# A change to a kernel

A Trainium2 kernel in Tile for eight cores. Each change is traced through the code before it is run; then its result is given, and at the end why.

## The inputs

From the reference program:

~~~python
D_MODEL = 1024
BATCH = 1
SEQ = 2048
DEPTH = 1
HEAD_DIM = 64
D_MIX = D_MODEL
D_SB = D_MIX // 2
SB_HEADS = D_SB // HEAD_DIM
D_CONV = D_MIX // 4
CONV_GROUPS = D_CONV // HEAD_DIM
CONV_WIDTH = 3
D_POOL = D_MIX - D_SB - D_CONV
POOL_WINDOWS = (2, 4, 8, 16)
POOL_GROUPS = len(POOL_WINDOWS)
POOL_GROUP_DIM = D_POOL // POOL_GROUPS
D_IN = 3 * D_SB + 3 * D_CONV + D_POOL
SPLITS = (D_SB, 2 * D_SB, 3 * D_SB, 3 * D_SB + D_CONV, 3 * D_SB + 2 * D_CONV, 3 * D_SB + 3 * D_CONV)
D_FF = 4 * D_MODEL
Q_BLOCK = 128
DEEPNORM_ALPHA = (2 * DEPTH) ** 0.25
DEEPNORM_BETA = (8 * DEPTH) ** -0.25
LN_EPS = 1e-5
RMS_EPS = 1e-6
kernel_name = "hybrid_sb_attn_shortconv_pool_deepnorm"
_drawn_inputs = setup_float32
def setup_float32(seed: int = 0) -> dict:
    key = jax.random.key(0)
    ks = jax.random.split(key, 16)
    f32 = jnp.float32
    x = jax.random.normal(ks[0], (BATCH, SEQ, D_MODEL), f32)
    w_in = jax.random.normal(ks[1], (DEPTH, D_MODEL, D_IN), f32) * D_MODEL ** -0.5
    conv_w = jax.random.normal(ks[2], (DEPTH, CONV_WIDTH, D_CONV), f32) * CONV_WIDTH ** -0.5
    pool_w = jax.random.normal(ks[3], (DEPTH, POOL_GROUPS, POOL_GROUP_DIM, POOL_GROUP_DIM), f32) * POOL_GROUP_DIM ** -0.5
    pool_scale = 1.0 + 0.1 * jax.random.normal(ks[4], (DEPTH, D_POOL), f32)
    mix_norm_g = 1.0 + 0.02 * jax.random.normal(ks[5], (DEPTH, D_MIX), f32)
    w_o = jax.random.normal(ks[6], (DEPTH, D_MIX, D_MODEL), f32) * (D_MIX ** -0.5) * DEEPNORM_BETA
    ln1_g = 1.0 + 0.02 * jax.random.normal(ks[7], (DEPTH, D_MODEL), f32)
    ln1_b = 0.02 * jax.random.normal(ks[8], (DEPTH, D_MODEL), f32)
    w_up = jax.random.normal(ks[9], (DEPTH, D_MODEL, D_FF), f32) * D_MODEL ** -0.5
    w_down = jax.random.normal(ks[10], (DEPTH, D_FF, D_MODEL), f32) * (D_FF ** -0.5) * DEEPNORM_BETA
    ln2_g = 1.0 + 0.02 * jax.random.normal(ks[11], (DEPTH, D_MODEL), f32)
    ln2_b = 0.02 * jax.random.normal(ks[12], (DEPTH, D_MODEL), f32)
    return {"x": x, "w_in": w_in, "conv_w": conv_w, "pool_w": pool_w,
            "pool_scale": pool_scale, "mix_norm_g": mix_norm_g, "w_o": w_o,
            "ln1_g": ln1_g, "ln1_b": ln1_b, "w_up": w_up, "w_down": w_down,
            "ln2_g": ln2_g, "ln2_b": ln2_b}
def setup_float32(seed=0):
    import zlib
    import numpy as np
    out = dict(_drawn_inputs(seed))
    spreads = {}
    factors = {'mix_norm_g': 5.837, 'ln1_g': 2.741, 'ln1_b': 2.841, 'ln2_g': 2.829, 'ln2_b': 2.887}
    for name, (base, spread) in spreads.items():
        noise = np.random.default_rng([zlib.crc32(name.encode()), seed]).standard_normal(out[name].shape)
        drawn = base * np.exp(spread * noise) if base else spread * noise
        out[name] = __import__('jax').numpy.asarray(drawn.astype(out[name].dtype))
    for name, factor in factors.items():
        out[name] = (out[name] * factor).astype(out[name].dtype)
    return out
def setup_inputs():
    return {k: jnp.asarray(v).astype(jnp.bfloat16) for k, v in setup_float32(0).items()}
~~~

## The kernel

This version passes the check below.

~~~python
import numpy as np
import ml_dtypes
import concourse.bass as bass
from concourse import mybir
from concourse.kernels.custom_comms.mesh import (
    tile_mesh_allgather_device,
    tile_mesh_alltoall_device,
)
BF = mybir.dt.bfloat16
F16 = mybir.dt.float16
F32 = mybir.dt.float32
AF = mybir.ActivationFunctionType
ALU = mybir.AluOpType
AX = mybir.AxisListType
GROUPS = [list(range(8))]
ALPHA = 2.0 ** 0.25
LN_EPS = 1e-5
RMS_EPS = 1e-6
WINS = (2, 4, 8, 16)
def input_shard_spec():
    return {}
def _consts():
    s = np.arange(128)
    ident = np.eye(128)
    mask = np.where(s[:, None] >= s[None, :], -30000.0, 0.0)
    g2 = np.zeros((128, 2))
    g2[:64, 0] = 1.0 / 64
    g2[64:, 1] = 1.0 / 64
    sel = np.zeros((128, 8, 128))
    for hb in range(8):
        for ch in range(128):
            sel[hb * 2 + ch // 64, hb, ch] = 1.0
    cb = np.concatenate([ident, mask, g2, sel.reshape(128, 1024)], 1).astype(ml_dtypes.bfloat16)
    negt = np.where(s[:, None] >= s[None, :], -1.0, 0.0)
    pat = np.zeros((128, 16, 16))
    for j in range(16):
        pat[:, j, :j] = -1.0
    ch_ = np.concatenate([negt, pat.reshape(128, 256)], 1).astype(np.float16)
    invw = np.zeros((128, 2))
    corr = np.ones((128, 2, 8, 16))
    for b in range(2):
        for hf in range(2):
            w = WINS[2 * b + hf]
            invw[64 * hf:64 * hf + 64, b] = 1.0 / w
            for pos in range(16):
                corr[64 * hf:64 * hf + 64, b, 0, pos] = w / min(pos + 1, w)
    nh = np.full((128, 16), -0.5)
    cf = np.concatenate([invw, corr.reshape(128, 256), nh], 1).astype(np.float32)
    return cb, ch_, cf
def kernel(tc, ins, outs):
    nc = tc.nc
    out = outs[0]
    x = ins["x"][0]
    w_in = ins["w_in"][0].rearrange("(o p) e -> p o e", p=128)
    pid_sp = nc.sync.partition_id()
    pid_dve = nc.vector.partition_id()
    cb_np, ch_np, cf_np = _consts()
    cb_d = nc.inline_tensor(cb_np, name="const_bf")
    ch_d = nc.inline_tensor(ch_np, name="const_hf")
    cf_d = nc.inline_tensor(cf_np, name="const_fl")
    chain = [None]
    def act_ordered(inst):
        if chain[0] is not None:
            tc.add_manual_dep(
                inst.ins, chain[0].ins.name,
                mybir.DependencyInfo(mybir.DependencyClass.NoSync, mybir.DependencyReason.DATA),
                reason="activation table phase order")
        chain[0] = inst
    UB = 32768 + 33024
    with (
        tc.sbuf_pool(name="big", bufs=1) as big,
        tc.sbuf_pool(name="cst", bufs=1) as cst,
        tc.sbuf_pool(name="al", bufs=1) as al,
        tc.sbuf_pool(name="wk", bufs=2) as wk,
        tc.psum_pool(name="psz", bufs=2) as psz,
        tc.psum_pool(name="pso", bufs=2) as pso,
        tc.psum_pool(name="psm", bufs=2) as psm,
        tc.tile_pool(name="dr", bufs=1, space=bass.MemoryType.DRAM) as dr,
    ):
        xT = big.tile([128, 8, 2064], BF, name="xT", offset=32768)
        wconv = big.tile([128, 8, 1024], BF, name="wconv", offset=16384)
        L = [
            big.tile([128, 1280], F16, name="L0", offset=UB),
            big.tile([128, 4 * 512 + 1280], F16, name="L1", offset=UB + 2560),
            big.tile([128, 8 * 512 + 1280], F16, name="L2", offset=UB + 16384),
            big.tile([128, 12 * 512 + 1280], F16, name="L3", offset=UB + 32768),
        ]
        xl = big.tile([128, 8, 2, 144], BF, name="xl", offset=UB + 9216)
        QZ = big.tile([128, 2048], BF, name="QZ", offset=UB + 49152)
        KZ = big.tile([128, 2048], BF, name="KZ", offset=UB + 49152 + 4096)
        V = big.tile([128, 16, 64], BF, name="V", offset=UB + 49152 + 8192)
        wqkv = big.tile([128, 8, 192], BF, name="wqkv", offset=UB + 49152 + 10240)
        cb = cst.tile([128, 1282], BF, name="cb")
        chh = cst.tile([128, 384], F16, name="chh")
        cf32 = cst.tile([128, 274], F32, name="cf32")
        ident, mask, g2 = cb[:, 0:128], cb[:, 128:256], cb[:, 256:258]
        sel = cb[:, 258:1282].rearrange("p (a b) -> p a b", a=8)
        negt = chh[:, 0:128]
        pat = chh[:, 128:384].rearrange("p (a b) -> p a b", a=16)
        invw = cf32[:, 0:2]
        corr = cf32[:, 2:258].rearrange("p (b q) -> p b q", b=2)
        neghalf = cf32[:, 258:274]
        for k in range(3):
            nc.sync.dma_start(out=wqkv[:, :, 64 * k:64 * k + 64],
                              in_=w_in[:, :, bass.ds(pid_sp * 64 + 512 * k, 64)])
        for c in range(4):
            nc.sync.dma_start_transpose(out=xT[:, :, 16 + 512 * c:16 + 512 * c + 512],
                                        in_=x[512 * c:512 * c + 512, :])
            if c == 0:
                nc.sync.dma_start(out=cb[:], in_=cb_d[:])
                nc.sync.dma_start(out=chh[:], in_=ch_d[:])
        nc.sync.dma_start(out=cf32[:], in_=cf_d[:])
        nc.gpsimd.memset(xT[:, :, 0:16], 0.0)
        nc.gpsimd.memset(KZ[64:128, :], 0.0)
        wi_c = ins["w_in"][0].rearrange("(o p) e -> p o e", p=128)
        for o in range(2):
            nc.sync.dma_start(out=wconv[:, 4 * o:4 * o + 4, :], in_=wi_c[:, 4 * o:4 * o + 4, 1536:2560])
        pb = cst.tile([128, 30], BF, name="pb")
        pf = cst.tile([128, 30], F32, name="pf")
        gab = cst.tile([64, 1], BF, name="gab")
        gaf = cst.tile([64, 1], F32, name="gaf")
        with nc.allow_non_contiguous_dma(reason="per-partition parameters"):
            nc.sync.dma_start(out=gab[:], in_=ins["mix_norm_g"][0].rearrange("(p o) -> p o", o=1)[bass.ds(pid_sp * 64, 64), :])
            for b in range(2):
                nc.sync.dma_start(out=pb[:, 3 * b:3 * b + 3],
                                  in_=ins["conv_w"][0][:, 128 * b:128 * b + 128].rearrange("w p -> p w"))
            nc.sync.dma_start(out=pb[:, 6:8], in_=ins["pool_scale"][0].rearrange("(b p) -> p b", p=128))
            nc.sync.dma_start(out=pb[:, 8:12], in_=ins["mix_norm_g"][0][512:1024].rearrange("(b p) -> p b", p=128))
            nc.sync.dma_start(out=pb[:, 12:20], in_=ins["ln1_g"][0].rearrange("(b p) -> p b", p=128))
            nc.sync.dma_start(out=pb[:, 20:28], in_=ins["ln1_b"][0].rearrange("(b p) -> p b", p=128))
        nc.vector.memset(pb[:, 28:30], 0.0)
        nc.vector.tensor_copy(out=pf[:], in_=pb[:])
        nc.vector.tensor_copy(out=gaf[:], in_=gab[:])
        pw = cst.tile([128, 2, 128], BF, name="pw")
        nc.gpsimd.memset(pw[:], 0.0)
        for g in range(4):
            hf = g % 2
            nc.sync.dma_start(out=pw[64 * hf:64 * hf + 64, g // 2, 64 * hf:64 * hf + 64], in_=ins["pool_w"][0][g])
        woa = cst.tile([128, 4, 1024], BF, name="woa")
        woc = cst.tile([128, 4, 1024], BF, name="woc")
        wo_v = ins["w_o"][0][0:512, :].rearrange("(r k p) n -> r p k n", r=8, k=4)
        for r in range(8):
            nc.sync.dma_start(out=woa[16 * r:16 * r + 16, :, :], in_=wo_v[r])
        nc.sync.dma_start(out=woc[:], in_=ins["w_o"][0][512:1024, :].rearrange("(c p) n -> p c n", p=128))
        xr = cst.tile([128, 2, 1024], BF, name="xr")
        for h in range(2):
            nc.sync.dma_start(out=xr[:, h, :], in_=x[bass.ds(pid_sp * 128 + 1024 * h, 128), :])
        bc = cst.tile([128, 4, 1024], BF, name="bc")
        for i, nm in enumerate(("ln1_g", "ln1_b", "ln2_g", "ln2_b")):
            nc.sync.dma_start(out=bc[:, i, :], in_=ins[nm][0:1, :].to_broadcast([128, 1024]))
        wup = []
        wup_v = ins["w_up"][0].rearrange("(o p) f -> p o f", p=128)
        for q in range(4):
            t = big.tile([128, 8, 1024], BF, name=f"wup{q}", offset=16384 * q)
            for o in range(2):
                nc.sync.dma_start(out=t[:, 4 * o:4 * o + 4, :], in_=wup_v[:, 4 * o:4 * o + 4, 1024 * q:1024 * q + 1024])
            wup.append(t)
        def inproj(c):
            ps = psm.tile([128, 512], F32, name="mm")
            sl = slice(16 + 512 * c, 16 + 512 * c + 512)
            for d in range(8):
                nc.tensor.matmul(ps[:], lhsT=wqkv[:, d, 0:128], rhs=xT[:, d, sl], start=d == 0, stop=d == 7)
            cs = slice(512 * c, 512 * c + 512)
            nc.vector.tensor_scalar(out=QZ[:, cs], in0=ps[:], scalar1=0.125, scalar2=None, op0=ALU.mult)
            nc.vector.tensor_copy(out=KZ[0:64, cs], in_=ps[64:128, :])
            pv = psm.tile([128, 4, 64], F32, name="mm")
            for tb in range(4):
                for d in range(8):
                    nc.tensor.matmul(pv[:, tb, :], lhsT=xT[:, d, 16 + 512 * c + 128 * tb:16 + 512 * c + 128 * tb + 128],
                                     rhs=wqkv[:, d, 128:192], start=d == 0, stop=d == 7)
            nc.vector.tensor_copy(out=V[:, 4 * c:4 * c + 4, :], in_=pv[:])
        def groups(c):
            res = []
            off = 0
            for j in range(0, 4 * c, 2):
                res.append((off, 1024, [(j, 0, 512, 0), (j + 1, 0, 512, 512)]))
                off += 1024
            res.append((off, 1024, [(4 * c, 0, 512, 0), (4 * c + 1, 128, 384, 512), (4 * c + 3, 384, 128, 896)]))
            off += 1024
            res.append((off, 256, [(4 * c + 2, 256, 256, 0)]))
            return res
        def scores(z, c, part, last):
            j, t0, w, po = part
            diag = j >= 4 * c
            nc.tensor.matmul(z[:, po:po + w], lhsT=KZ[:, 128 * j:128 * j + 128],
                             rhs=QZ[:, 512 * c + t0:512 * c + 512], start=True, stop=True)
            if diag:
                nc.tensor.matmul(z[:, po:po + 128], lhsT=ident, rhs=mask, start=False, stop=True, skip_group_check=True)
        def phase1(c):
            for off, tot, parts in groups(c):
                z = psz.tile([128, 1024], F32, name="z")
                for part in parts:
                    scores(z, c, part, True)
                act_ordered(nc.scalar.activation(out=L[c][:, off:off + tot], in_=z[:, 0:tot], func=AF.Softplus))
        def phase2(c, snd):
            loc = {}
            for off, tot, parts in groups(c):
                for (j, t0, w, po) in parts:
                    loc[j] = (off + po, t0)
            car = psm.tile([128, 4, 16], F32, name="mm")
            for ii in range(4):
                i = 4 * c + ii
                for j in range(i + 1):
                    lo, t0 = loc[j]
                    lo = lo + 128 * ii - t0
                    nc.tensor.matmul(car[:, ii, :], lhsT=L[c][:, lo:lo + 128], rhs=pat[:, j, :],
                                     start=j == 0, stop=j == i)
            cfx = wk.tile([128, 4, 16], F32, name="cfx")
            act_ordered(nc.scalar.activation(out=cfx[:], in_=car[:], func=AF.Exp))
            acc = wk.tile([128, 4, 64], F32, name="acc")
            seen = set()
            for off, tot, parts in groups(c):
                z = psz.tile([128, 1024], F32, name="z")
                for part in parts:
                    j, t0, w, po = part
                    scores(z, c, part, False)
                    nc.tensor.matmul(z[:, po:po + w], lhsT=negt, rhs=L[c][:, off + po:off + po + w],
                                     start=False, stop=True, skip_group_check=True)
                at = wk.tile([128, 1024], BF, name="at", bufs=3)
                act_ordered(nc.scalar.activation(out=at[:, 0:tot], in_=z[:, 0:tot], func=AF.Exp))
                O = pso.tile([128, 8, 64], F32, name="O")
                idx = 0
                for (j, t0, w, po) in parts:
                    for ii in range(t0 // 128, 4):
                        lo = po + 128 * ii - t0
                        nc.tensor.matmul(O[:, idx, :], lhsT=at[:, lo:lo + 128], rhs=V[:, j, :], start=True, stop=True)
                        if ii not in seen:
                            seen.add(ii)
                            nc.vector.tensor_scalar(out=acc[:, ii, :], in0=O[:, idx, :], scalar1=cfx[:, ii, j:j + 1],
                                                    scalar2=None, op0=ALU.mult)
                        else:
                            nc.vector.scalar_tensor_tensor(out=acc[:, ii, :], in0=O[:, idx, :], scalar=cfx[:, ii, j:j + 1],
                                                           in1=acc[:, ii, :], op0=ALU.mult, op1=ALU.add)
                        idx += 1
            sq = wk.tile([128, 4, 64], F32, name="sq", bufs=1)
            nc.vector.tensor_tensor(out=sq[:], in0=acc[:], in1=acc[:], op=ALU.mult)
            ss = wk.tile([128, 4], F32, name="ss")
            nc.vector.tensor_reduce(out=ss[:], in_=sq[:], axis=AX.X, op=ALU.add)
            nc.vector.tensor_scalar(out=ss[:], in0=ss[:], scalar1=1.0 / 64, scalar2=RMS_EPS, op0=ALU.mult, op1=ALU.add)
            rs = wk.tile([128, 4], F32, name="rs")
            nc.gpsimd.tensor_tensor(out=rs[:], in0=ss[:], in1=neghalf[:, 0:4], op=ALU.pow)
            on = wk.tile([128, 4, 64], BF, name="on")
            nc.vector.tensor_tensor(out=on[:], in0=acc[:], in1=rs[:].unsqueeze(2).to_broadcast([128, 4, 64]), op=ALU.mult)
            pT = psm.tile([64, 4, 128], BF, name="mm")
            for ii in range(4):
                nc.tensor.transpose(pT[:, ii, :], on[:, ii, :], ident)
            s0 = 4 * (c % 2)
            nc.vector.tensor_scalar(out=snd[:, s0:s0 + 4, :], in0=pT[:], scalar1=gaf[:], scalar2=None, op0=ALU.mult)
        mixc = cst.tile([128, 4, 2, 128], BF, name="mixc")
        def convpool():
            for h in range(2):
                nc.vector.tensor_copy(out=xl[:, :, h, :], in_=xT[:, :, bass.ds(pid_dve * 128 + 1024 * h, 144)])
            def proj(blk):
                ps = psm.tile([128, 2, 144], F32, name="mm")
                for d in range(8):
                    nc.tensor.matmul(ps[:], lhsT=wconv[:, d, 128 * blk:128 * blk + 128],
                                     rhs=xl[:, d, :, :], start=d == 0, stop=d == 7)
                return ps
            ys = []
            for b in range(2):
                pc = proj(2 + b)
                cs_ = al.tile([128, 2, 144], F32, name="cs_", offset=8448)
                nc.vector.tensor_copy(out=cs_[:], in_=pc[:])
                ph = proj(4 + b)
                u = al.tile([128, 2, 144], F32, name="u", offset=6144)
                nc.vector.tensor_tensor(out=u[:], in0=cs_[:], in1=ph[:], op=ALU.mult)
                y = al.tile([128, 2, 128], F32, name="yc", offset=9600)
                nc.vector.tensor_scalar(out=y[:], in0=u[:, :, 14:142], scalar1=pf[:, 3 * b:3 * b + 1], scalar2=None, op0=ALU.mult)
                for tap in (1, 2):
                    nc.vector.scalar_tensor_tensor(out=y[:], in0=u[:, :, 14 + tap:142 + tap], scalar=pf[:, 3 * b + tap:3 * b + tap + 1],
                                                   in1=y[:], op0=ALU.mult, op1=ALU.add)
                pbg = proj(b)
                yb = al.tile([128, 2, 128], F32, name=f"yb{len(ys)}", offset=1024 * len(ys))
                nc.vector.tensor_tensor(out=yb[:], in0=y[:], in1=pbg[:, :, 16:144], op=ALU.mult)
                ys.append(yb)
            for b in range(2):
                pp = proj(6 + b)
                s1 = al.tile([128, 2, 144], F32, name="s1", offset=7296)
                nc.vector.tensor_copy(out=s1[:], in_=pp[:])
                lev = big.tile([128, 4, 2, 144], F32, name="lev", offset=UB + 16384 + 10752)
                prev = s1
                src = None
                nlev = 2 if b == 0 else 4
                start = 0
                pv_ap = s1[:]
                for li in range(nlev):
                    sh = 1 << li
                    start += sh
                    last = li == nlev - 1
                    ps_ = slice(64, 128) if last else slice(0, 128)
                    nc.vector.tensor_tensor(out=lev[ps_, li, :, start:144], in0=pv_ap[ps_, :, start:144],
                                            in1=pv_ap[ps_, :, start - sh:144 - sh], op=ALU.add)
                    pv_ap = lev[:, li, :, :]
                wsum = al.tile([128, 2, 128], F32, name="wsum", offset=10624)
                nc.vector.tensor_copy(out=wsum[0:64], in_=lev[0:64, nlev - 2, :, 16:144])
                nc.vector.tensor_copy(out=wsum[64:128], in_=lev[64:128, nlev - 1, :, 16:144])
                nc.vector.tensor_tensor(out=wsum[:, 0, 0:16], in0=wsum[:, 0, 0:16],
                                        in1=corr[:, b, bass.ds(pid_dve * 16, 16)], op=ALU.mult)
                pld = al.tile([128, 2, 128], BF, name="pld", offset=11648)
                nc.vector.scalar_tensor_tensor(out=pld[:], in0=wsum[:], scalar=invw[:, b:b + 1], in1=s1[:, :, 16:144],
                                               op0=ALU.mult, op1=ALU.subtract)
                py = psm.tile([128, 2, 128], F32, name="mm")
                nc.tensor.matmul(py[:], lhsT=pw[:, b, :], rhs=pld[:], start=True, stop=True)
                yb = al.tile([128, 2, 128], F32, name=f"yb{len(ys)}", offset=1024 * len(ys))
                nc.vector.tensor_scalar(out=yb[:], in0=py[:], scalar1=pf[:, 6 + b:7 + b], scalar2=None, op0=ALU.mult)
                ys.append(yb)
            st = psm.tile([128, 2, 4, 2], F32, name="mm")
            sqs = []
            for b in range(4):
                sqb = al.tile([128, 2, 128], BF, name=f"sqb{b}", offset=4096 + 512 * b)
                nc.gpsimd.tensor_tensor(out=sqb[:], in0=ys[b][:], in1=ys[b][:], op=ALU.mult)
                sqs.append(sqb)
            for h in range(2):
                for b in range(4):
                    nc.tensor.matmul(st[:, h, b, :], lhsT=sqs[b][:, h, :], rhs=g2, start=True, stop=True)
            ms = wk.tile([128, 16], F32, name="ms")
            nc.vector.tensor_scalar(out=ms[:], in0=st[:].rearrange("p a b c -> p (a b c)"), scalar1=RMS_EPS, scalar2=None, op0=ALU.add)
            rsf = wk.tile([128, 16], F32, name="rsf")
            nc.gpsimd.tensor_tensor(out=rsf[:], in0=ms[:], in1=neghalf, op=ALU.pow)
            rsb = wk.tile([128, 16], BF, name="rsb")
            nc.vector.tensor_copy(out=rsb[:], in_=rsf[:])
            pt = psm.tile([16, 128], BF, name="mm")
            nc.tensor.transpose(pt[:], rsb[:], ident)
            rT = wk.tile([16, 128], BF, name="rT")
            nc.vector.tensor_copy(out=rT[:], in_=pt[:])
            for h in range(2):
                pbc = psm.tile([128, 4, 128], F32, name="mm")
                for b in range(4):
                    nc.tensor.matmul(pbc[:, b, :], lhsT=sel[0:16, 4 * h + b, :], rhs=rT[:], start=True, stop=True)
                for b in range(4):
                    nc.vector.scalar_tensor_tensor(out=mixc[:, b, h, :], in0=ys[b][:, h, :], scalar=pf[:, 8 + b:9 + b],
                                                   in1=pbc[:, b, :], op0=ALU.mult, op1=ALU.mult)
        def rstd_of(mv):
            ve = wk.tile([128, 1], F32, name="ve")
            nc.vector.tensor_scalar(out=ve[:], in0=mv[:, 1:2], scalar1=LN_EPS, scalar2=None, op0=ALU.add)
            rr = wk.tile([128, 1], F32, name="rr")
            nc.gpsimd.tensor_tensor(out=rr[:], in0=ve[:], in1=neghalf[:, 0:1], op=ALU.pow)
            return rr
        def half_tail(h, mixa):
            pss = [psm.tile([128, 512], F32, name="mm") for _ in range(2)]
            for n in range(2):
                ns = slice(512 * n, 512 * n + 512)
                for k in range(8):
                    lhsT = mixc[:, k, h, :] if k < 4 else mixa[:, k - 4, :]
                    rhs = woc[:, k, ns] if k < 4 else woa[:, k - 4, ns]
                    nc.tensor.matmul(pss[n][:], lhsT=lhsT, rhs=rhs, start=k == 0, stop=k == 7)
            y = al.tile([128, 1024], F32, name="y", offset=8192)
            stt = wk.tile([128, 2, 6], F32, name="stt")
            for n in range(2):
                ns = slice(512 * n, 512 * n + 512)
                nc.vector.scalar_tensor_tensor(out=y[:, ns], in0=xr[:, h, ns], scalar=ALPHA, in1=pss[n][:], op0=ALU.mult, op1=ALU.add)
                nc.vector.bn_stats(out=stt[:, n, :], in_=y[:, ns])
            mv = wk.tile([128, 2], F32, name="mv")
            nc.vector.bn_aggr(out=mv[:], in_=stt[:])
            rr = rstd_of(mv)
            xn = wk.tile([128, 1024], BF, name="xn", bufs=1)
            nc.vector.tensor_scalar(out=xn[:], in0=y[:], scalar1=mv[:, 0:1], scalar2=rr[:], op0=ALU.subtract, op1=ALU.mult)
            px = psm.tile([128, 8, 128], BF, name="mm")
            for d in range(8):
                nc.tensor.transpose(px[:, d, :], xn[:, 128 * d:128 * d + 128], ident)
            x1T = wk.tile([128, 8, 128], BF, name="x1T", bufs=1)
            for d in range(8):
                if d % 2:
                    nc.scalar.activation(out=x1T[:, d, :], in_=px[:, d, :], func=AF.Identity,
                                         scale=pf[:, 12 + d:13 + d], bias=pf[:, 20 + d:21 + d])
                else:
                    nc.vector.tensor_scalar(out=x1T[:, d, :], in0=px[:, d, :], scalar1=pf[:, 12 + d:13 + d],
                                            scalar2=pf[:, 20 + d:21 + d], op0=ALU.mult, op1=ALU.add)
            nc.gpsimd.tensor_tensor(out=y[:], in0=xn[:], in1=bc[:, 0, :], op=ALU.mult)
            nc.gpsimd.tensor_tensor(out=y[:], in0=y[:], in1=bc[:, 1, :], op=ALU.add)
            resid = wk.tile([128, 1024], BF, name="resid", bufs=1)
            nc.gpsimd.tensor_scalar(out=resid[:], in0=y[:], scalar1=ALPHA, scalar2=None, op0=ALU.mult)
            hid = al.tile([128, 32, 128], BF, name="hid", offset=0)
            for f4 in range(8):
                pu = psm.tile([128, 4, 128], F32, name="mm")
                for f in range(4):
                    fb = 4 * f4 + f
                    wq = wup[fb // 8]
                    fo = 128 * (fb % 8)
                    for d in range(8):
                        nc.tensor.matmul(pu[:, f, :], lhsT=wq[:, d, fo:fo + 128], rhs=x1T[:, d, :], start=d == 0, stop=d == 7)
                rl = wk.tile([128, 4, 128], F32, name="rl")
                nc.scalar.activation(out=rl[:], in_=pu[:], func=AF.Relu)
                nc.vector.tensor_tensor(out=hid[:, 4 * f4:4 * f4 + 4, :], in0=rl[:], in1=rl[:], op=ALU.mult)
            pd = [psm.tile([128, 512], F32, name="mm") for _ in range(2)]
            for n in range(2):
                nc.tensor.matmul(pd[n][:], lhsT=ident, rhs=resid[:, 512 * n:512 * n + 512], start=True, stop=False)
            for fb in range(32):
                for n in range(2):
                    nc.tensor.matmul(pd[n][:], lhsT=hid[:, fb, :], rhs=wdn[fb // 8][:, fb % 8, 512 * n:512 * n + 512],
                                     start=False, stop=fb == 31)
            st2 = wk.tile([128, 2, 6], F32, name="stt")
            for n in range(2):
                nc.vector.bn_stats(out=st2[:, n, :], in_=pd[n][:])
            mv2 = wk.tile([128, 2], F32, name="mv")
            nc.vector.bn_aggr(out=mv2[:], in_=st2[:])
            rr2 = rstd_of(mv2)
            yo = wk.tile([128, 1024], BF, name="yo", bufs=1)
            for n in range(2):
                ns = slice(512 * n, 512 * n + 512)
                xn2 = wk.tile([128, 512], BF, name="xn2", bufs=1)
                nc.vector.tensor_scalar(out=xn2[:], in0=pd[n][:], scalar1=mv2[:, 0:1], scalar2=rr2[:], op0=ALU.subtract, op1=ALU.mult)
                nc.vector.tensor_tensor(out=xn2[:], in0=xn2[:], in1=bc[:, 2, ns], op=ALU.mult)
                nc.vector.tensor_tensor(out=yo[:, ns], in0=xn2[:], in1=bc[:, 3, ns], op=ALU.add)
            gat = dr.tile([8, 128, 1024], BF, name=f"gat{h}")
            tile_mesh_allgather_device(tc, gat[:], yo[:], "R p f -> S R p f", replica_groups=GROUPS)
            nc.sync.dma_start(out=out[0][1024 * h:1024 * h + 1024, :].rearrange("(r p) f -> r p f", r=8), in_=gat[:])
        snd = [cst.tile([64, 8, 128], BF, name=f"snd{h}") for h in range(2)]
        mixa = [cst.tile([128, 4, 128], BF, name=f"mixa{h}") for h in range(2)]
        def a2a(h):
            tile_mesh_alltoall_device(tc, mixa[h][:], snd[h][:], "R (k p) S t -> S (R p) k t",
                                      sizes={"k": 4}, replica_groups=GROUPS)
        inproj(0)
        phase1(0)
        inproj(1)
        phase1(1)
        inproj(2)
        inproj(3)
        phase2(0, snd[0])
        phase2(1, snd[0])
        a2a(0)
        convpool()
        phase1(2)
        phase1(3)
        phase2(2, snd[1])
        phase2(3, snd[1])
        a2a(1)
        wdn = []
        wdn_v = ins["w_down"][0].rearrange("(o p) f -> p o f", p=128)
        for q in range(4):
            t = big.tile([128, 8, 1024], BF, name=f"wdn{q}", offset=UB + 16384 * q)
            for o in range(2):
                nc.sync.dma_start(out=t[:, 4 * o:4 * o + 4, :], in_=wdn_v[:, 8 * q + 4 * o:8 * q + 4 * o + 4, :])
            wdn.append(t)
        half_tail(0, mixa[0])
        half_tail(1, mixa[1])
~~~

## The check

Each version is built for the chip and then run in the instruction-level simulator with its race detector on. The run must end, and the outputs must be finite and agree with the reference within bounds. A version can fail by a data race, a semaphore race, a deadlock, NaN or inf, wrong values, a read of memory that it has not written, or a refusal by the build. The simulator fills memory that was never written with NaN and refuses most reads of bytes that still belong to an earlier tile. Tile gives a tile its slot at its first write; tiles of one tag take their slots in the order in which the code first writes them, while other ready work may be reordered; a deadlock over slots is found when the kernel is built.

## Change 1, to the kernel above

~~~diff
--- before.py
+++ after.py
@@ -52,7 +52,6 @@
     out = outs[0]
     x = ins["x"][0]
     w_in = ins["w_in"][0].rearrange("(o p) e -> p o e", p=128)
-    pid_sp = nc.sync.partition_id()
     pid_dve = nc.vector.partition_id()
     cb_np, ch_np, cf_np = _consts()
     cb_d = nc.inline_tensor(cb_np, name="const_bf")
@@ -72,9 +71,7 @@
         tc.sbuf_pool(name="cst", bufs=1) as cst,
         tc.sbuf_pool(name="al", bufs=1) as al,
         tc.sbuf_pool(name="wk", bufs=2) as wk,
-        tc.psum_pool(name="psz", bufs=2) as psz,
-        tc.psum_pool(name="pso", bufs=2) as pso,
-        tc.psum_pool(name="psm", bufs=2) as psm,
+        tc.psum_pool(name="psm", bufs=1) as psm,
         tc.tile_pool(name="dr", bufs=1, space=bass.MemoryType.DRAM) as dr,
     ):
         xT = big.tile([128, 8, 2064], BF, name="xT", offset=32768)
@@ -100,15 +97,19 @@
         invw = cf32[:, 0:2]
         corr = cf32[:, 2:258].rearrange("p (b q) -> p b q", b=2)
         neghalf = cf32[:, 258:274]
+        def load_x(c):
+            nc.sync.dma_start_transpose(out=xT[:, :, 16 + 512 * c:16 + 512 * c + 512],
+                                        in_=x[512 * c:512 * c + 512, :])
+        load_x(0)
+        pid_sp = nc.sync.partition_id()
         for k in range(3):
             nc.sync.dma_start(out=wqkv[:, :, 64 * k:64 * k + 64],
                               in_=w_in[:, :, bass.ds(pid_sp * 64 + 512 * k, 64)])
-        for c in range(4):
-            nc.sync.dma_start_transpose(out=xT[:, :, 16 + 512 * c:16 + 512 * c + 512],
-                                        in_=x[512 * c:512 * c + 512, :])
-            if c == 0:
-                nc.sync.dma_start(out=cb[:], in_=cb_d[:])
-                nc.sync.dma_start(out=chh[:], in_=ch_d[:])
+        nc.sync.dma_start(out=cb[:], in_=cb_d[:])
+        load_x(1)
+        nc.sync.dma_start(out=chh[:], in_=ch_d[:])
+        load_x(2)
+        load_x(3)
         nc.sync.dma_start(out=cf32[:], in_=cf_d[:])
         nc.gpsimd.memset(xT[:, :, 0:16], 0.0)
         nc.gpsimd.memset(KZ[64:128, :], 0.0)
@@ -163,7 +164,7 @@
             cs = slice(512 * c, 512 * c + 512)
             nc.vector.tensor_scalar(out=QZ[:, cs], in0=ps[:], scalar1=0.125, scalar2=None, op0=ALU.mult)
             nc.vector.tensor_copy(out=KZ[0:64, cs], in_=ps[64:128, :])
-            pv = psm.tile([128, 4, 64], F32, name="mm")
+            pv = psm.tile([128, 4, 64], F32, name="ff")
             for tb in range(4):
                 for d in range(8):
                     nc.tensor.matmul(pv[:, tb, :], lhsT=xT[:, d, 16 + 512 * c + 128 * tb:16 + 512 * c + 128 * tb + 128],
@@ -186,13 +187,13 @@
                              rhs=QZ[:, 512 * c + t0:512 * c + 512], start=True, stop=True)
             if diag:
                 nc.tensor.matmul(z[:, po:po + 128], lhsT=ident, rhs=mask, start=False, stop=True, skip_group_check=True)
-        def phase1(c):
+        def phase1(c, psz):
             for off, tot, parts in groups(c):
                 z = psz.tile([128, 1024], F32, name="z")
                 for part in parts:
                     scores(z, c, part, True)
                 act_ordered(nc.scalar.activation(out=L[c][:, off:off + tot], in_=z[:, 0:tot], func=AF.Softplus))
-        def phase2(c, snd):
+        def phase2(c, snd, psz, pso):
             loc = {}
             for off, tot, parts in groups(c):
                 for (j, t0, w, po) in parts:
@@ -208,7 +209,6 @@
             cfx = wk.tile([128, 4, 16], F32, name="cfx")
             act_ordered(nc.scalar.activation(out=cfx[:], in_=car[:], func=AF.Exp))
             acc = wk.tile([128, 4, 64], F32, name="acc")
-            seen = set()
             for off, tot, parts in groups(c):
                 z = psz.tile([128, 1024], F32, name="z")
                 for part in parts:
@@ -220,18 +220,33 @@
                 act_ordered(nc.scalar.activation(out=at[:, 0:tot], in_=z[:, 0:tot], func=AF.Exp))
                 O = pso.tile([128, 8, 64], F32, name="O")
                 idx = 0
+                todo = []
                 for (j, t0, w, po) in parts:
                     for ii in range(t0 // 128, 4):
                         lo = po + 128 * ii - t0
                         nc.tensor.matmul(O[:, idx, :], lhsT=at[:, lo:lo + 128], rhs=V[:, j, :], start=True, stop=True)
-                        if ii not in seen:
-                            seen.add(ii)
-                            nc.vector.tensor_scalar(out=acc[:, ii, :], in0=O[:, idx, :], scalar1=cfx[:, ii, j:j + 1],
-                                                    scalar2=None, op0=ALU.mult)
-                        else:
-                            nc.vector.scalar_tensor_tensor(out=acc[:, ii, :], in0=O[:, idx, :], scalar=cfx[:, ii, j:j + 1],
-                                                           in1=acc[:, ii, :], op0=ALU.mult, op1=ALU.add)
                         idx += 1
+                    todo.append((j, t0 // 128, idx - (4 - t0 // 128), 4 - t0 // 128))
+                pr = wk.tile([128, 8, 64], F32, name="pr")
+                if parts[0][2] == 512 and parts[-1][2] == 512:
+                    j = parts[0][0]
+                    nc.vector.tensor_tensor(
+                        out=pr[:].rearrange("p (a b) c -> p a b c", a=2), in0=O[:].rearrange("p (a b) c -> p a b c", a=2),
+                        in1=cfx[:, :, j:j + 2].rearrange("p b a -> p a b").unsqueeze(3).to_broadcast([128, 2, 4, 64]), op=ALU.mult)
+                else:
+                    for (j, i0, x0, n) in todo:
+                        nc.vector.tensor_tensor(out=pr[:, x0:x0 + n, :], in0=O[:, x0:x0 + n, :],
+                                                in1=cfx[:, i0:4, j:j + 1].to_broadcast([128, n, 64]), op=ALU.mult)
+                for (j, i0, x0, n) in todo:
+                    if j == 0:
+                        continue
+                    if j == 1 and c > 0:
+                        nc.vector.tensor_tensor(out=acc[:], in0=pr[:, 0:4, :], in1=pr[:, 4:8, :], op=ALU.add)
+                    elif c == 0 and j == 1:
+                        nc.vector.tensor_copy(out=acc[:, 0:1, :], in_=pr[:, 0:1, :])
+                        nc.vector.tensor_tensor(out=acc[:, 1:4, :], in0=pr[:, 1:4, :], in1=pr[:, 4:7, :], op=ALU.add)
+                    else:
+                        nc.vector.tensor_tensor(out=acc[:, i0:4, :], in0=acc[:, i0:4, :], in1=pr[:, x0:x0 + n, :], op=ALU.add)
             sq = wk.tile([128, 4, 64], F32, name="sq", bufs=1)
             nc.vector.tensor_tensor(out=sq[:], in0=acc[:], in1=acc[:], op=ALU.mult)
             ss = wk.tile([128, 4], F32, name="ss")
@@ -251,7 +266,7 @@
             for h in range(2):
                 nc.vector.tensor_copy(out=xl[:, :, h, :], in_=xT[:, :, bass.ds(pid_dve * 128 + 1024 * h, 144)])
             def proj(blk):
-                ps = psm.tile([128, 2, 144], F32, name="mm")
+                ps = psm.tile([128, 2, 144], F32, name="ff" if blk % 2 else "mm")
                 for d in range(8):
                     nc.tensor.matmul(ps[:], lhsT=wconv[:, d, 128 * blk:128 * blk + 128],
                                      rhs=xl[:, d, :, :], start=d == 0, stop=d == 7)
@@ -299,7 +314,7 @@
                 pld = al.tile([128, 2, 128], BF, name="pld", offset=11648)
                 nc.vector.scalar_tensor_tensor(out=pld[:], in0=wsum[:], scalar=invw[:, b:b + 1], in1=s1[:, :, 16:144],
                                                op0=ALU.mult, op1=ALU.subtract)
-                py = psm.tile([128, 2, 128], F32, name="mm")
+                py = psm.tile([128, 2, 128], F32, name="ff")
                 nc.tensor.matmul(py[:], lhsT=pw[:, b, :], rhs=pld[:], start=True, stop=True)
                 yb = al.tile([128, 2, 128], F32, name=f"yb{len(ys)}", offset=1024 * len(ys))
                 nc.vector.tensor_scalar(out=yb[:], in0=py[:], scalar1=pf[:, 6 + b:7 + b], scalar2=None, op0=ALU.mult)
@@ -324,7 +339,7 @@
             rT = wk.tile([16, 128], BF, name="rT")
             nc.vector.tensor_copy(out=rT[:], in_=pt[:])
             for h in range(2):
-                pbc = psm.tile([128, 4, 128], F32, name="mm")
+                pbc = psm.tile([128, 4, 128], F32, name="ff")
                 for b in range(4):
                     nc.tensor.matmul(pbc[:, b, :], lhsT=sel[0:16, 4 * h + b, :], rhs=rT[:], start=True, stop=True)
                 for b in range(4):
@@ -336,26 +351,29 @@
             rr = wk.tile([128, 1], F32, name="rr")
             nc.gpsimd.tensor_tensor(out=rr[:], in0=ve[:], in1=neghalf[:, 0:1], op=ALU.pow)
             return rr
-        def half_tail(h, mixa):
-            pss = [psm.tile([128, 512], F32, name="mm") for _ in range(2)]
-            for n in range(2):
-                ns = slice(512 * n, 512 * n + 512)
-                for k in range(8):
-                    lhsT = mixc[:, k, h, :] if k < 4 else mixa[:, k - 4, :]
-                    rhs = woc[:, k, ns] if k < 4 else woa[:, k - 4, ns]
-                    nc.tensor.matmul(pss[n][:], lhsT=lhsT, rhs=rhs, start=k == 0, stop=k == 7)
+        def half_tail(h, mixa, pool, tags):
+            tg = [0]
+            def pst(shape, dt=F32):
+                t = pool.tile(shape, dt, name=tags[tg[0] % len(tags)])
+                tg[0] += 1
+                return t
             y = al.tile([128, 1024], F32, name="y", offset=8192)
             stt = wk.tile([128, 2, 6], F32, name="stt")
             for n in range(2):
                 ns = slice(512 * n, 512 * n + 512)
-                nc.vector.scalar_tensor_tensor(out=y[:, ns], in0=xr[:, h, ns], scalar=ALPHA, in1=pss[n][:], op0=ALU.mult, op1=ALU.add)
+                ps = pst([128, 512])
+                for k in range(8):
+                    lhsT = mixc[:, k, h, :] if k < 4 else mixa[:, k - 4, :]
+                    rhs = woc[:, k, ns] if k < 4 else woa[:, k - 4, ns]
+                    nc.tensor.matmul(ps[:], lhsT=lhsT, rhs=rhs, start=k == 0, stop=k == 7)
+                nc.vector.scalar_tensor_tensor(out=y[:, ns], in0=xr[:, h, ns], scalar=ALPHA, in1=ps[:], op0=ALU.mult, op1=ALU.add)
                 nc.vector.bn_stats(out=stt[:, n, :], in_=y[:, ns])
             mv = wk.tile([128, 2], F32, name="mv")
             nc.vector.bn_aggr(out=mv[:], in_=stt[:])
             rr = rstd_of(mv)
             xn = wk.tile([128, 1024], BF, name="xn", bufs=1)
             nc.vector.tensor_scalar(out=xn[:], in0=y[:], scalar1=mv[:, 0:1], scalar2=rr[:], op0=ALU.subtract, op1=ALU.mult)
-            px = psm.tile([128, 8, 128], BF, name="mm")
+            px = pst([128, 8, 128], BF)
             for d in range(8):
                 nc.tensor.transpose(px[:, d, :], xn[:, 128 * d:128 * d + 128], ident)
             x1T = wk.tile([128, 8, 128], BF, name="x1T", bufs=1)
@@ -366,13 +384,9 @@
                 else:
                     nc.vector.tensor_scalar(out=x1T[:, d, :], in0=px[:, d, :], scalar1=pf[:, 12 + d:13 + d],
                                             scalar2=pf[:, 20 + d:21 + d], op0=ALU.mult, op1=ALU.add)
-            nc.gpsimd.tensor_tensor(out=y[:], in0=xn[:], in1=bc[:, 0, :], op=ALU.mult)
-            nc.gpsimd.tensor_tensor(out=y[:], in0=y[:], in1=bc[:, 1, :], op=ALU.add)
-            resid = wk.tile([128, 1024], BF, name="resid", bufs=1)
-            nc.gpsimd.tensor_scalar(out=resid[:], in0=y[:], scalar1=ALPHA, scalar2=None, op0=ALU.mult)
             hid = al.tile([128, 32, 128], BF, name="hid", offset=0)
             for f4 in range(8):
-                pu = psm.tile([128, 4, 128], F32, name="mm")
+                pu = pst([128, 4, 128])
                 for f in range(4):
                     fb = 4 * f4 + f
                     wq = wup[fb // 8]
@@ -381,17 +395,25 @@
                         nc.tensor.matmul(pu[:, f, :], lhsT=wq[:, d, fo:fo + 128], rhs=x1T[:, d, :], start=d == 0, stop=d == 7)
                 rl = wk.tile([128, 4, 128], F32, name="rl")
                 nc.scalar.activation(out=rl[:], in_=pu[:], func=AF.Relu)
-                nc.vector.tensor_tensor(out=hid[:, 4 * f4:4 * f4 + 4, :], in0=rl[:], in1=rl[:], op=ALU.mult)
-            pd = [psm.tile([128, 512], F32, name="mm") for _ in range(2)]
-            for n in range(2):
-                nc.tensor.matmul(pd[n][:], lhsT=ident, rhs=resid[:, 512 * n:512 * n + 512], start=True, stop=False)
-            for fb in range(32):
-                for n in range(2):
-                    nc.tensor.matmul(pd[n][:], lhsT=hid[:, fb, :], rhs=wdn[fb // 8][:, fb % 8, 512 * n:512 * n + 512],
-                                     start=False, stop=fb == 31)
+                eng = nc.gpsimd if h == 0 else nc.vector
+                eng.tensor_tensor(out=hid[:, 4 * f4:4 * f4 + 4, :], in0=rl[:], in1=rl[:], op=ALU.mult)
+                if f4 == 0:
+                    nc.gpsimd.tensor_tensor(out=y[:], in0=xn[:], in1=bc[:, 0, :], op=ALU.mult)
+                elif f4 == 1:
+                    nc.gpsimd.tensor_tensor(out=y[:], in0=y[:], in1=bc[:, 1, :], op=ALU.add)
+                elif f4 == 2:
+                    resid = wk.tile([128, 1024], BF, name="resid", bufs=1)
+                    nc.gpsimd.tensor_scalar(out=resid[:], in0=y[:], scalar1=ALPHA, scalar2=None, op0=ALU.mult)
+            y2 = al.tile([128, 1024], F32, name="y", offset=8192)
             st2 = wk.tile([128, 2, 6], F32, name="stt")
             for n in range(2):
-                nc.vector.bn_stats(out=st2[:, n, :], in_=pd[n][:])
+                ns = slice(512 * n, 512 * n + 512)
+                pd = pst([128, 512])
+                nc.tensor.matmul(pd[:], lhsT=ident, rhs=resid[:, ns], start=True, stop=False)
+                for fb in range(32):
+                    nc.tensor.matmul(pd[:], lhsT=hid[:, fb, :], rhs=wdn[fb // 8][:, fb % 8, ns], start=False, stop=fb == 31)
+                nc.scalar.activation(out=y2[:, ns], in_=pd[:], func=AF.Copy)
+                nc.vector.bn_stats(out=st2[:, n, :], in_=pd[:])
             mv2 = wk.tile([128, 2], F32, name="mv")
             nc.vector.bn_aggr(out=mv2[:], in_=st2[:])
             rr2 = rstd_of(mv2)
@@ -399,7 +421,7 @@
             for n in range(2):
                 ns = slice(512 * n, 512 * n + 512)
                 xn2 = wk.tile([128, 512], BF, name="xn2", bufs=1)
-                nc.vector.tensor_scalar(out=xn2[:], in0=pd[n][:], scalar1=mv2[:, 0:1], scalar2=rr2[:], op0=ALU.subtract, op1=ALU.mult)
+                nc.vector.tensor_scalar(out=xn2[:], in0=y2[:, ns], scalar1=mv2[:, 0:1], scalar2=rr2[:], op0=ALU.subtract, op1=ALU.mult)
                 nc.vector.tensor_tensor(out=xn2[:], in0=xn2[:], in1=bc[:, 2, ns], op=ALU.mult)
                 nc.vector.tensor_tensor(out=yo[:, ns], in0=xn2[:], in1=bc[:, 3, ns], op=ALU.add)
             gat = dr.tile([8, 128, 1024], BF, name=f"gat{h}")
@@ -410,27 +432,29 @@
         def a2a(h):
             tile_mesh_alltoall_device(tc, mixa[h][:], snd[h][:], "R (k p) S t -> S (R p) k t",
                                       sizes={"k": 4}, replica_groups=GROUPS)
-        inproj(0)
-        phase1(0)
-        inproj(1)
-        phase1(1)
-        inproj(2)
-        inproj(3)
-        phase2(0, snd[0])
-        phase2(1, snd[0])
-        a2a(0)
-        convpool()
-        phase1(2)
-        phase1(3)
-        phase2(2, snd[1])
-        phase2(3, snd[1])
-        a2a(1)
-        wdn = []
-        wdn_v = ins["w_down"][0].rearrange("(o p) f -> p o f", p=128)
-        for q in range(4):
-            t = big.tile([128, 8, 1024], BF, name=f"wdn{q}", offset=UB + 16384 * q)
-            for o in range(2):
-                nc.sync.dma_start(out=t[:, 4 * o:4 * o + 4, :], in_=wdn_v[:, 8 * q + 4 * o:8 * q + 4 * o + 4, :])
-            wdn.append(t)
-        half_tail(0, mixa[0])
-        half_tail(1, mixa[1])
+        with tc.psum_pool(name="psz", bufs=2) as psz, tc.psum_pool(name="pso", bufs=2) as pso:
+            inproj(0)
+            phase1(0, psz)
+            inproj(1)
+            phase1(1, psz)
+            inproj(2)
+            inproj(3)
+            phase2(0, snd[0], psz, pso)
+            phase2(1, snd[0], psz, pso)
+            a2a(0)
+            convpool()
+            phase1(2, psz)
+            phase1(3, psz)
+            phase2(2, snd[1], psz, pso)
+            phase2(3, snd[1], psz, pso)
+            a2a(1)
+            wdn = []
+            wdn_v = ins["w_down"][0].rearrange("(o p) f -> p o f", p=128)
+            for q in range(4):
+                t = big.tile([128, 8, 1024], BF, name=f"wdn{q}", offset=UB + 16384 * q)
+                for o in range(2):
+                    nc.sync.dma_start(out=t[:, 4 * o:4 * o + 4, :], in_=wdn_v[:, 8 * q + 4 * o:8 * q + 4 * o + 4, :])
+                wdn.append(t)
+            half_tail(0, mixa[0], psm, ("ff",))
+        with tc.psum_pool(name="psb", bufs=3) as psb:
+            half_tail(1, mixa[1], psb, ("p0",))
~~~

### Trace

1. Hunks in the diff's order.
 - `pid_sp` moves to after `load_x(0)`; its first use is now the `wqkv` loop.
 - `psz` and `pso` leave the outer `with`; `psm` goes to `bufs=1`.
 - The load order of `xT`, `wqkv`, `cb`, `chh` changes.
 - `pv`, odd `proj` blocks, `py` and `pbc` move to tag `ff`.
 - `phase1` and `phase2` take pools as arguments.
 - `phase2` drops `seen`, adds `pr = wk.tile([128, 8, 64], F32, name="pr")` and rewrites the sums into `acc`.
 - `half_tail` takes a pool and tags, uses one PSUM tile at a time, squares `hid` on GpSimd for h=0, delays the `y`/`resid` work into the f4 loop, and adds `y2` under the name `y`.
 - The main sequence is wrapped in the `psz`/`pso` pools; `psb` with three buffers serves the second tail.

2. Load order. `pid_sp` is defined before the `bass.ds(pid_sp * 64 + 512 * k, 64)` that uses it, and later uses follow as well. All transposes are issued from one queue, SP, so they remain one transpose stream. Columns 0:16 of `xT` are still written by the GpSimd memset. Closed.

3. PSUM banks. `psm` holds tags `mm` and `ff`, one bank each: 2. `z` is 1024 fp32 = 4096 bytes = 2 banks, two buffers: 4. `O` is 2048 bytes, two buffers: 2. The total is 8 of 8. `psb` takes 3 after the inner pools have closed, beside 2 for `psm`. It fits.

4. Can a one-slot tag deadlock? In `inproj`, `ps` (mm) is read by two Vector ops and `pv` (ff) by one copy, each before the next of its tag. In `convpool` b=0: `proj(2)` takes mm and is copied into `cs_`; `proj(4)` takes mm afterwards and is consumed into `u`; `proj(0)` takes mm after that. For b=1 the same holds on ff with blocks 3, 5, 1. `proj(6)` is copied to `s1` before `py` (ff); `proj(7)` (ff) is copied to `s1` before its `py` (ff). `st`, then `pt`, use mm in turn, and the two `pbc` use ff in turn. In `phase2`, `car` is read by the Exp before `pT` is written. No tile needs a second live one of its tag.

5. `half_tail` with `("ff",)`: `ps` for n=0 is consumed by the `y` write before n=1; `px` is 8·128·2 = 2048 bytes, one bank, drained into `x1T`; each `pu` is drained by Relu; each `pd` is drained by the Copy and by `bn_stats`. No later step returns to an old tile, because `xn2` now reads `y2`. Closed.

6. `y2` shares name and offset with `y` (8192 to 12288). The last read of `y` makes `resid`; `pd` reads `resid`, and `y2` is written from `pd`. The old tile is finished by then. `hid` covers 0 to 8192, so the two do not overlap. The GpSimd square reads `rl` and writes `hid`, both SBUF, which is legal.

7. The new sums. For c=0, the first group gives todo (0,0,0,4), (1,1,4,3), (3,3,7,1). `parts[-1][2]` is 128, so the else branch fills `pr` 0:4, 4:7, 7:8. Then `acc[0]` is copied, `acc[1:4]` = `pr[1:4]` + `pr[4:7]`, and `acc[3]` gains `pr[7]`. The second group (2,2,0,2) adds `pr[0:2]` to `acc[2:4]`. For c=1, the pair (0,1) writes all of `acc` from `pr[0:4]` + `pr[4:8]`; j=2,3 add four each; the diagonal adds 4, 3, 1, then 2. For c=3 the last full pair, j=10,11, takes the four-way form. All values match the old sums, and every read of `acc` follows its write.

8. Operands of that four-way form: `O` viewed as [128,2,4,64] and `cfx` as [128,2,4] with a zero step of 64. That is three free dims, and only `O` lies in PSUM, within the one-PSUM-input rule on the Trainium skill's PSUM page. Closed.

9. SBUF space. Is there room for two more 2048-byte slots of `pr`? Bytes per partition:
 - `big`: the farthest end is `wdn3`: 65792 + 49152 + 16384 = 131328.
 - `cst`: cb 2564, chh 768, cf32 1096, pb 60, pf 120, gab and gaf 6, pw 512, woa 8192, woc 8192, xr 4096, bc 8192, mixc 2048, snd 4096, mixa 2048 = 41990.
 - `al`: 12288, the end of `y`.
 - `wk` before: cfx 512, acc 2048, at 6144, sq 1024, on 1024, rT 512, xn 2048, x1T 2048, resid 2048, rl 4096, yo 2048, xn2 1024 = 24576, plus about 700 for the small statistics tiles.
 The sum before is 131328 + 41990 + 12288 + 24576 + 700, about 210900, without padding.

10. The Trainium skill's SBUF page gives 224 KiB active less 16 KiB of descriptor scratch, about 208 KiB: 229376 − 16384 = 212992. The earlier kernel fits with about 2100 bytes left, consistent with its passing. `pr` adds 8·64·4 = 2048 bytes times `bufs=2` = 4096, giving about 215000, about 2000 over.

11. Does another hunk give space back? `resid` is still 2048 with one buffer, `y2` reuses the `y` offset, and no `wk` or `cst` tile is dropped. The released pools are PSUM only. The `wk` pool is open for the whole kernel, and its tags each hold their own slots, so `pr` cannot sit inside another's bytes. Padding only adds.

12. Weighing. Data flow, PSUM slots and arithmetic come out consistent. The one fault found is space: an overrun of about 2 KB per partition, independent of schedule and met when the kernel is built. The remaining doubt is whether the usable size is exactly 212992 bytes, since the page says "≈208 KiB". The forecast is a refusal by the build for lack of SBUF.

Verdict before the run: the build refuses it (chance of passing: 21 in 100).

### Result

The version was refused by the build.

~~~text
ValueError: Not enough space for pool "wk" with 28.75 kb per partition, max_allocated=0 in MemoryType.SB. There was 26.46875 kb per partition left
Pool allocated at kernel.py:83
~~~

## Trying a fix

Step 10 found it: `wk` asks for 28.75 kb against 26.46875 kb left, an excess of 2336 bytes, which the 4096 bytes of `pr` bring about. One buffer fewer saves only 2048. `rl` has the same 2048-byte size and two buffers, and comes later, so sharing its slots suffices.

~~~diff
--- before.py
+++ after.py
@@ -228,5 +228,5 @@
                         idx += 1
                     todo.append((j, t0 // 128, idx - (4 - t0 // 128), 4 - t0 // 128))
-                pr = wk.tile([128, 8, 64], F32, name="pr")
+                pr = wk.tile([128, 8, 64], F32, name="rl")
                 if parts[0][2] == 512 and parts[-1][2] == 512:
                     j = parts[0][0]
~~~

Sharing the `rl` slots drops `wk` to 24.75 kb, below 26.46875 kb, and both buffers remain. Every `pr` is written in `phase2`, before any `rl` of `half_tail` in code order, and `phase2` never needs the `ff` bank that a waiting `pu` may hold, so no slot cycle arises. PSUM stays at eight banks. What remains is a fault of the four-way product or of the later pool `psb` that the refusal hid. Chance of passing: 87 in 100.

The patched version passed the check.

The pass confirms that `wk` fits once `pr` shares the slots of `rl`, and that the build finds no deadlock over them; the patched version was not run on a chip. This cures the fault and keeps both buffers. It gives up an overlap: the first Relu of `half_tail` comes after the first write of the last `pr` in the order of the shared tag, and it waits for a slot that a `pr` has left. Giving `pr` one buffer and letting `sq` use it would also save enough, 3072 bytes, but was not run.

## Why change 1 failed

The deciding rule comes from the message: a pool whose tiles have no `offset=`, as `wk` here, needs room for the slots of all its tags at once, and that size must fit in what the earlier pools leave. The SBUF page of the Trainium skill gives the total. Tiles of one tag share slots sized to the largest of them, while a new tag without `offset=` adds its bytes times `bufs`. Before the change, `wk` had no `pr` and fitted with 1760 bytes to spare.

On a chip. The build refuses this version, so no program exists and nothing reaches a chip.

The trace in hindsight. Steps 9 to 11 decided it, with the right cause. One number in step 9 is false: "about 700 for the small statistics tiles", in a sum said to be "without padding". The code gives ss 32, rs 32, ms 128, rsf 128, rsb 64, ve 8, rr 8, stt 96, mv 16, which is 512 unpadded, or 768 padded to 32. Step 10 sets that sum against 212992, and both of its results are off: the "about 2100 bytes left" to the earlier kernel is 1760, and the overrun reckoned at about 2000 is 2336 by the message. The padding in `cst` (122 bytes), the 68 bytes by which 768 exceeds 700, and the lower limit below make up the difference.

The doubt in step 12 over the exact limit is settled: padded, the other three pools take 185728, and 27104 were left, a usable 212832, only 160 below 212992. The refusal says nothing of PSUM slots and sums; the patched version passed with those lines unchanged.

To carry over. When a change adds a tile with a new tag and no `offset=` to a pool in a nearly full SBUF, multiply its bytes by its `bufs` (the tile's own where given, else the pool's) and add up all pools in bytes, small tiles padded. A tag whose slots are at least as large, and whose tiles have the same `bufs`, can lend them without growing the pool, as long as the waits for its slots, with first writes kept in code order, form no cycle.
